# A change to a kernel

A Trainium2 kernel in raw Bass. Each change is traced through the code before it is run; then its result is given, and at the end why.

## The inputs

From the reference program:

~~~python
D_MODEL = 1024
BATCH = 1
SEQ = 256
DEPTH = 2
CHUNK = 64
N_META = 16
N_MIXERS = 2
EPS = 1e-6
GLA_HEADS = 4
GLA_KEY = D_MODEL // 2
GLA_DK = GLA_KEY // GLA_HEADS
GLA_DV = D_MODEL // GLA_HEADS
GLA_GATE_RANK = 16
GLA_TAU = 16.0
GLA_IN = 2 * GLA_KEY + 2 * D_MODEL
ATT_HEADS = 8
ATT_HEAD_DIM = D_MODEL // ATT_HEADS
KV_LATENT = 256
IDX_HEADS = 8
IDX_DIM = 64
TOPK_MAX = 256
Q_BLOCK = 128
DSA_IN = ATT_HEADS * ATT_HEAD_DIM + KV_LATENT + IDX_HEADS * IDX_DIM + IDX_DIM + IDX_HEADS
REL_BUCKETS = 32
REL_MAX_DIST = 128
D_FF = -(-(8 * D_MODEL) // (3 * 256)) * 256
N_GLA = (DEPTH + 1) // 2
N_DSA = DEPTH // 2
N_A = DEPTH // 2
N_B = DEPTH - N_A
LEFT_CHUNKS = 8
BAND = (LEFT_CHUNKS + 1) * CHUNK
PAD = LEFT_CHUNKS * CHUNK
D_RNN = D_MODEL
LRU_BLOCKS = 8
LRU_BW = D_RNN // LRU_BLOCKS
CONV_W = 4
LRU_C = 8.0
N_HEADS = 16
HEAD_DIM = D_MODEL // N_HEADS
MAX_REL = 2 * CHUNK
MIN_REL = -(CHUNK - 1)
NREL = MAX_REL - MIN_REL + 1
D_FF_2 = 4 * D_MODEL
def setup_inputs(seed=0):
    out = dict(first_inputs(seed))
    for name, value in second_inputs(seed + 1).items():
        if name != "x":
            out[name + "_2"] = value
    return out
def setup_inputs(seed=0):
    import zlib
    import numpy as np
    out = dict(_drawn_inputs(seed))
    spreads = {}
    factors = {'dsa_g_kv': 3.384,
     'a_b_gate_2': 8.0,
     'kv_norm_2': 4.582,
     'k_norm_2': 8.0,
     'b_norm_2': 8.0,
     'b_q_norm_2': 8.0,
     'b_rel_bias_2': 7.367}
    for name, (base, spread) in spreads.items():
        noise = np.random.default_rng([zlib.crc32(name.encode()), seed]).standard_normal(out[name].shape)
        drawn = base * np.exp(spread * noise) if base else spread * noise
        out[name] = __import__('jax').numpy.asarray(drawn.astype(out[name].dtype))
    for name, factor in factors.items():
        out[name] = (out[name] * factor).astype(out[name].dtype)
    return out
~~~

## The kernel

This version passes the check below. Parts that the changes do not touch are left out, as marked.

~~~python
from contextlib import ExitStack
import concourse.bass as bass
import numpy as np
from concourse import mybir
F32 = mybir.dt.float32
F32R = mybir.dt.float32r
BF16 = mybir.dt.bfloat16
ALU = mybir.AluOpType
ACT = mybir.ActivationFunctionType
AX = mybir.AxisListType
P = 128
D = 1024
KD = D // P
META = 16
SEQ = 256
T = META + SEQ
# ... lines 17 to 20 left out
GLA_HEADS, GLA_DK, GLA_DV, RANK = 4, 128, 256, 16
# ... lines 22 to 39 left out
LINE1 = 400
NEG_INADMISSIBLE = -1.0e38
NEG_TAKEN = -3.0e38
MASKED = -1.0e30
# ... lines 44 to 50 stand in the diff
          ("dsa_c", 3), ("dsa_qidx", 4), ("dsa_q", 4), ("uk", 2), ("uv", 2), ("dsa_q2nd", 4), ("dsa_out", 8),
          ("ffn1_in", 2 * FFT), ("ffn1_out", 3 * KD),
          ("lru_in", 18), ("lru_out", 8), ("mlp0_in", FF2T), ("mlp0_out", 4 * KD),
          ("k2", 8), ("q2", 8), ("v2", 8), ("o2", 8), ("mlp1_in", FF2T), ("mlp1_out", 4 * KD)]
LRU_IN = ["r0", "r1", "r2", "r3", "r4", "r5", "g0", "r6", "r7", "y0", "y1", "g1", "y2", "y3", "y4", "y5", "y6", "y7"]
LRU_BANK = {t: i for i, t in enumerate(t for t in LRU_IN if t[0] != "g")}
FIRST, UNITS = {}, 0
for _name, _n in PHASES:
    FIRST[_name] = UNITS
    UNITS += _n
MT_OF = [("k", 4), ("v", 8), ("q", 4), ("r", 8), ("gla_out", 8), ("ffn0_in", 44), ("ffn0_out", 8),
         ("dsa_c", 3), ("dsa_qidx", 4), ("dsa_q", 4), ("dsa_q2nd", 4), ("dsa_out", 8),
         ("ffn1_in", 44), ("ffn1_out", 8), ("lru_in", 16), ("lru_out", 8),
# ... lines 64 to 69 left out
COLS = {}
# ... lines 71 to 75 left out
    COLS[_name] = _c
    _c += _n
NCOLS = _c
# ... lines 79 to 105 left out
def skewed_biases(rel_bias, rel2):
# ... lines 107 to 109 left out
    bias2 = rel2[:, ::-1][:, at].transpose(1, 0, 2).copy()
# ... lines 111 to 119 left out
def build(nc, hT, weights, cols, w_a2, bias1_rows, bias2_rows, constants, outT):
    ctx = ExitStack()
    with ctx:
        def sb(name, shape, dt=F32):
# ... lines 124 to 130 stand in the diff
        h = sb("h", [P, KD, T])
        x_pad = sb("x_pad", [P, 32])
        x_hi_rows = sb("x_hi", [P, KD * ROW + 64], F32R)
        x_lo_rows = sb("x_lo", [P, KD * ROW + 64], F32R)
        x_pad_behind = sb("x_pad_behind", [P, 16])
        x_hi, x_lo = (Rows(tile, origin=-META) for tile in (x_hi_rows, x_lo_rows))
# ... lines 137 to 146 left out
        par = sb("par", [P, NCOLS])
# ... lines 148 to 176 left out
        dtot = get("dtot", [P, 4, len(CHUNKS)])
        k_tok = get("k_tok", [P, 2, GLA_HEADS * GLA_DK])
        v_tok = get("v_tok", [P, 2, D])
        S = get("S", [P, 2, GLA_HEADS, GLA_DV])
# ... lines 181 to 186 stand in the diff
        stack, get = region()
        gate_s = get("gate_s", [P, 2, T])
        up_s = get("up_s", [P, 2, T])
        silu_s = get("silu_s", [P, 2, T])
# ... lines 191 to 278 left out
        pa = [bank("pa0"), bank("pa1")]
        pt = bank("pt")
# ... lines 281 to 286 left out
        raw_loaded = [sem(f"raw_loaded{s}") for s in range(RING)]
        hi_ready = sem("hi_ready")
        lo_ready = sem("lo_ready")
        units_used = sem("units_used")
        acc_free = sem("acc_free")
        h_loaded = [sem(f"h_loaded{n}") for n in range(4)]
# ... lines 293 to 297 left out
        x_ready = sem("x_ready")
# ... lines 299 to 303 left out
        def s_(name):
            if name not in sems:
                sems[name] = sem(name)
            return sems[name]
# ... lines 308 to 312 left out
        def col(name, n=0):
            return par[:, COLS[name] + n:COLS[name] + n + 1]
        def dcol(name, n):
            return par[:, bass.ds(n + COLS[name], 1)]
        def tile_read(phase, n=0):
            return n + (MT[phase] + 1)
        NORMS = ["mix0", "ffn0", "mix1", "ffn1", "final", "mlp0", "att2", "mlp1"]
        NORM = {n: k for k, n in enumerate(NORMS)}
        XB = {"mix0": 0, "ffn0": 8, "mix1": 16, "ffn1": 24, "lru": 33, "mlp0": 42, "att2": 51, "mlp1": 60}
        block = ctx.enter_context(nc.Block())
# ... lines 323 to 335 stand in the diff
            sp.dma_start(con[:, :], constants).then_inc(in_loaded, 16)
            def reload_rings(first, stop):
                with sp.Fori(first, stop) as i:
                    for s in range(RING):
                        sp.wait_ge(lo_ready, i * RING + (s + 1 - RING))
                        sp.dma_start(w_raw[:, s, :], weights[bass.ds(i * RING + s, 1), :, :]
                                     .rearrange("a p n -> p (a n)")).then_inc(raw_loaded[s], 16)
            gate_units = [FIRST["lru_in"] + e for e, item in enumerate(LRU_IN) if item[0] == "g"]
            ring_a, ring_b = (gate_units[0] + RING) // RING, (gate_units[1] + RING) // RING + 1
            reload_rings(1, ring_a)
            for u in range(ring_a * RING, ring_b * RING):
                if u - RING in gate_units:
                    sp.wait_ge(units_used, u + 1 - RING)
                else:
                    sp.wait_ge(lo_ready, u + 1 - RING)
                sp.dma_start(w_raw[:, u % RING, :], weights[u, :, :]).then_inc(raw_loaded[u % RING], 16)
            reload_rings(ring_b, UNITS // RING)
            for u in range(UNITS // RING * RING, UNITS):
                sp.wait_ge(lo_ready, u + 1 - RING)
                sp.dma_start(w_raw[:, u % RING, :], weights[u, :, :]).then_inc(raw_loaded[u % RING], 16)
            for n0, n1 in ((0, 2), (2, 4), (4, 6), (6, 7), (7, 8)):
                sp.wait_ge(acc_free, tile_read("mlp1_out", n1 - 1))
                sp.dma_start(outT[:, n0:n1, :], h[:, n0:n1, META:T]).then_inc(s_("out_stored"), 16)
            sp.wait_ge(s_("out_stored"), 80)
        @block.gpsimd
        def _(pool):
            allt, xt = slice(0, T), slice(META, T)
            def add_squares(norm, tok):
                k = NORM[norm]
                two = norm == "final"
# ... lines 366 to 373 left out
                with pool.Fori(2, KD) as n:
                    pool.wait_ge(sq_ready, n + (KD * k + 1))
                    pool.wait_ge(sq_added, n + ((KD - 1) * k - 1))
                    pool.tensor_tensor(flat(sqsum[:, tok]), sq[:, bass.ds(n, 1), tok], flat(sqsum[:, tok]), ALU.add)\
                        .then_inc(sq_added, 1)
                    if two:
                        pool.wait_ge(s_("sqg_ready"), n + 1)
# ... lines 381 to 386 stand in the diff
            for n in (2, 3):
                pool.wait_ge(sq_ready, n + 1)
                pool.wait_ge(sq_added, n - 1)
                pool.tensor_tensor(sqsum[:, :], sqsum[:, :], sq[:, n, :], ALU.add).then_inc(sq_added, 1)
            for c, (lo, hi) in enumerate(CHUNKS):
                pool.wait_ge(s_("osq_ready"), c + 1)
                pairs = o_sq[:, :, lo:hi].rearrange("p (g two) t -> p g two t", two=2)
                pool.tensor_tensor(o_sq2[:, :, lo:hi], pairs[:, :, 0, :], pairs[:, :, 1, :], ALU.add)\
                    .then_inc(s_("osq_added"), 1)
            add_squares("ffn0", allt)
            add_squares("mix1", allt)
# ... lines 398 to 403 left out
            for norm in ("ffn1", "final"):
                add_squares(norm, xt)
# ... lines 406 to 409 left out
            for i in range(LATE_SQUARES):
                pool.wait_ge(s_("sq2_hi_ready"), i + 1)
                pool.tensor_tensor(sq2_lo[:, i % 4, :], sq2[:, i % 4, :], sq2_hi[:, i % 4, :].bitcast(F32),
                                   ALU.subtract).then_inc(s_("sq2_lo_ready"), 1)
# ... lines 414 to 423 left out
        def _(act):
            def split_hi(u, slot, turns):
                act.wait_ge(raw_loaded[slot], 16 * (turns + 1))
                if not (isinstance(u, int) and u < RING):
                    act.wait_ge(units_used, u - RING + 1)
                nc.scalar.copy(w_hi[:, slot, :], w_raw[:, slot, :]).then_inc(hi_ready, 1)
# ... lines 430 to 436 left out
            def make_x(gain, n, tok, hi=x_hi):
                nc.scalar.activation(hi[:, n, tok], h[:, n, tok], ACT.Copy, scale=col(gain, n)).then_inc(xhi_ready, 1)
# ... lines 439 to 441 left out
            def square(n, tok, dyn=False):
                nn = bass.ds(n, 1) if dyn else slice(n, n + 1)
                nc.scalar.activation(sq[:, nn, tok], h[:, nn, tok], ACT.Square).then_inc(sq_ready, 1)
            def root(norm, tok):
                act.wait_ge(stat_ready, NORM[norm] + 1)
                nc.scalar.activation(std[:, tok], stat[:, 0:tok.stop - tok.start], ACT.Sqrt, bias=eps[:, 0:1], scale=1.0 / D)\
                    .then_inc(std_ready, 1)
            def residual(phase, kunits, gain, tok, hi=x_hi):
                for n in range(KD):
# ... lines 451 to 453 left out
                    square(n, tok)
                    if gain:
                        make_x(gain, n, tok, hi)
                    if gain == "final_a":
# ... lines 458 to 460 left out
            allt, xt = slice(0, T), slice(META, T)
            st = slice(0, SEQ)
            def split_next(*units):
                for u in units:
# ... lines 465 to 484 stand in the diff
            for n in range(4):
                act.wait_ge(s_("z_ready"), n + 1)
                nc.scalar.activation(zabs[:, n, :], z[:, n, :], ACT.Abs).then_inc(s_("zabs_ready"), 1)
            act.wait_ge(s_("act_awake"), 1)
            nc.scalar.activation(spl[:, :], par[:, COLS["lam"]:COLS["lam"] + 8], ACT.Abs).then_inc(s_("lam_abs"), 1)
            split_next(10)
# ... lines 491 to 494 left out
            split_next(11)
# ... lines 496 to 499 left out
            split_next(12, 13, 14)
# ... lines 501 to 509 left out
            for c, (lo, hi) in enumerate(CHUNKS):
# ... lines 511 to 517 left out
                nc.scalar.activation(o_T[:, :, lo:hi], o_ps, ACT.Copy, scale=GLA_DK ** -0.5).then_inc(s_("o_copied"), 1)
# ... lines 519 to 524 left out
            def lead_gated(n):
                act.wait_ge(s_("gated"), n + 1)
                nc.scalar.copy(ga_hi[:, n, allt], o_T[:, n, :]).then_inc(s_("ga_hi_ready"), 1)
# ... lines 528 to 537 left out
            def gated_mlp(layer, tok):
                norm = f"ffn{layer}"
# ... lines 540 to 586 left out
            for n in range(2):
                act.wait_ge(s_("cn_ready"), n + 1)
                nc.scalar.copy(c_hi[:, n, :], c_T[:, n, :]).then_inc(s_("chi_ready"), 1)
# ... lines 590 to 600 left out
            for i in range(8):
# ... lines 602 to 607 left out
                nc.scalar.copy(kh[:, i, :], acc[i % 4][:, 0:T]).then_inc(s_("kh_copied"), 1)
# ... lines 609 to 611 left out
            for g in range(6):
# ... lines 613 to 622 left out
                nc.scalar.copy(vh[0:n, b, k * 512:(k + 1) * 512], acc[g % 4][0:n, :]).then_inc(s_("vh_copied"), 1)
            nc.scalar.copy(ident_r[:, :], ident).then_inc(s_("ident_r_ready"), 1)
            for m in range(2):
                ahead("dsa_q2nd", m)
            for t in range(2 * ATT_HEADS + 4):
                if 2 <= t < 2 * ATT_HEADS + 2:
# ... lines 629 to 633 left out
                    nc.scalar.copy(pt1[:, k % 2, 0:n], trans1[k % 2][:, 0:n]).then_inc(s_("pt1_ready"), 1)
# ... lines 635 to 644 left out
                if t >= 4 and t % 2 == 0:
                    hd = t // 2 - 2
                    act.wait_ge(s_("pv1"), 2 * hd + 2)
                    nc.scalar.copy(at_hi[:, hd, :], acc[hd % 4][:, 0:SEQ]).then_inc(s_("at_hi_ready"), 1)
            residual("dsa_out", 1, "norm_ffn1", xt, xs_hi)
            gated_mlp(1, xt)
            def split_lru(*numbers):
                for k in numbers:
                    u = FIRST["lru_in"] + k
                    split_hi(u, u % RING, u // RING)
# ... lines 655 to 661 stand in the diff
            nc.scalar.activation(std[:, xt], pa[0][:, 0:SEQ], ACT.Sqrt, bias=eps[:, 3:4], scale=1.0 / D)\
                .then_inc(s_("std_lru"), 1)
            act.wait_ge(stat_ready, NORM["final"] + 1)
            nc.scalar.activation(std_final[:, xt], stat[:, 0:SEQ], ACT.Sqrt, bias=eps[:, 0:1], scale=1.0 / D)\
                .then_inc(std_ready, 1)
            def first_tap(n):
                act.wait_ge(acc_free, tile_read("lru_in", LRU_BANK[f"r{n}"]))
                nc.scalar.activation(cv[:, n % 2, 0, :], rec[:, n, 0:SEQ], ACT.Identity, scale=col("conv_w", n),
                                     bias=col("conv_b", n)).then_inc(s_("tap0_ready"), 1)
            def gate(n):
                if n % 4 < 3:
                    act.wait_ge(s_("gate_psum"), 3 * (n // 4) + n % 4 + 1)
                else:
                    act.wait_ge(units_used, FIRST["lru_in"] + LRU_IN.index(f"g{n // 4}") + 1)
# ... lines 676 to 693 left out
            def gelu(first, stop):
                act.wait_ge(acc_free, tile_read("lru_in", LRU_BANK[f"y{stop - 1}"]))
                nc.scalar.activation(gelu_s[:, first:stop, :], gate2[:, first:stop, :], ACT.Gelu_apprx_tanh)\
                    .then_inc(s_("gelu_ready"), 1)
            def lead_out(n):
                act.wait_ge(s_("lru_mid"), n + 1)
                nc.scalar.copy(lr_hi[:, n, :], b_s[:, n, :]).then_inc(s_("lr_hi_ready"), 1)
# ... lines 701 to 774 left out
            def square2(i, src):
# ... lines 776 to 781 left out
                nc.scalar.copy(sq2_hi[:, i % 4, :], sq2[:, i % 4, :]).then_inc(s_("sq2_hi_ready"), 1)
            for m in range(KD):
# ... lines 784 to 790 left out
                if m == 0:
                    nc.scalar.copy(hsel[:, :], con[:, C_HSEL:C_HSEL + 16 * KD + P]).then_inc(s_("hsel_ready"), 1)
                if m == 5:
                    nc.scalar.copy(hbrd[:, :], con[:, C_HBRD:C_HBRD + D]).then_inc(s_("hbrd_ready"), 1)
# ... lines 795 to 798 left out
            def query_unit(m):
                ahead("q2", m)
                if m == 1:
                    act.wait_ge(s_("k2rs_ready"), 1)
                    nc.scalar.copy(k2rs_hi[:, :], k2rs[:, :]).then_inc(s_("k2rs_hi_ready"), 1)
# ... lines 804 to 811 left out
            def attention_step(t, cast=None):
                if 3 <= t < HEADS2 + 3:
# ... lines 814 to 818 left out
                    nc.scalar.copy(pt2[:, k % 2, 0:c], pt[:, 0:c]).then_inc(s_("pt2_ready"), 1)
# ... lines 820 to 831 left out
                if t >= 5 and t % 2:
                    m = (t - 5) // 2
                    act.wait_ge(s_("pv2"), 2 * m + 2)
                    nc.scalar.copy(o2_hi[:, m, st], acc[2 + m % 2][:, 0:SEQ]).then_inc(s_("o2_hi_ready"), 1)
# ... lines 836 to 862 left out
        def _(pe):
            def unit(u, slot, out, xh, xl, tok, first, last, ntiles=TILES, k0=0, gate=None):
                pe.wait_ge(lo_ready, u + 1)
                for n in range(ntiles):
                    if gate is not None:
                        pe.wait_ge(gate[0], gate[1] + k0 + n + 1)
                    wh = w_hi[:, slot, n * P:(n + 1) * P]
                    wl = w_lo[:, slot, n * P:(n + 1) * P]
# ... lines 871 to 875 left out
            def four(phase, k, mt, stride, i, xh, xl, tok, gate=None, kunits=1, ktail=TILES, norm=None, norm_at=0,
                     first_x=None):
                n = tok.stop - tok.start
                for j in range(4):
                    m = mt + j + (4 * i if stride else 0)
                    if not (isinstance(m, int) and m < 4):
                        pe.wait_ge(acc_free, m - 3)
                    for c in range(kunits):
                        b = FIRST[phase] + k + kunits * j + c
                        u = b + stride * i if stride else b
                        hi, lo = first_x if first_x and j == 0 else (xh, xl)
                        unit(u, b % RING, acc[j][:, 0:n], hi, lo, tok, c == 0, c == kunits - 1,
                             ktail if c == kunits - 1 else TILES, TILES * c, gate if j == 0 else None)
                    if norm and j == norm_at:
                        sum_squares(*norm)
            def sum_squares(norm, tok):
                if norm == "final":
                    pe.wait_ge(s_("sqg_added"), KD - 1)
                    nc.tensor.matmul(pa[0][:, 0:SEQ], ones[:, :], sqg_sum[:, tok], start=True, stop=True)\
                        .then_inc(s_("sumg_ready"), 1)
                pe.wait_ge(sq_added, (KD - 1) * (NORM[norm] + 1))
                nc.tensor.matmul(stat[:, 0:tok.stop - tok.start], ones[:, :], sqsum[:, tok], start=True, stop=True)\
                    .then_inc(stat_ready, 1)
            def residual(phase, xh, xl, tok, kunits, ktail, gate):
                for i in range(2):
                    four(phase, 0, MT[phase], 4 * kunits, i, xh, xl, tok, gate, kunits, ktail)
            allt, xt = slice(0, T), slice(META, T)
            st = slice(0, SEQ)
            def wait_later(norm):
                pe.wait_ge(x_ready, XB[norm] + KD + 1)
            pe.wait_ge(setup, 5)
            def keep_warm(out, count):
# ... lines 908 to 926 stand in the diff
                unit(u, u % RING, acc[k % 4][:, 0:T], x_hi, x_lo, allt, True, True)
                if k == 0:
                    pe.wait_ge(s_("a1_ready"), 1)
# ... lines 930 to 933 left out
            def project_r(k):
                pe.wait_ge(acc_free, tile_read("r", k - 2) if k >= 2 else tile_read("q", k))
                u = FIRST["r"] + k
                unit(u, u % RING, acc[k % 2][:, 0:T], x_hi, x_lo, allt, True, True)
            def tile_products(u, n, out, xh, xl):
                wh = w_hi[:, u % RING, n * P:(n + 1) * P]
                wl = w_lo[:, u % RING, n * P:(n + 1) * P]
                nc.tensor.matmul(out, wh, xh[:, n, allt], start=n == 0, stop=False)
                nc.tensor.matmul(out, wh, xl[:, n, allt], start=False, stop=False)
                return nc.tensor.matmul(out, wl, xh[:, n, allt], start=False, stop=n == TILES - 1)
# ... lines 944 to 1012 left out
            pe.wait_ge(lo_ready, u + 1)
# ... lines 1014 to 1020 left out
            pe.wait_ge(lo_ready, u + 1)
# ... lines 1022 to 1032 left out
            pe.wait_ge(lo_ready, u + 2)
# ... lines 1034 to 1044 left out
            def gated_mlp(layer, tok):
                norm = f"ffn{layer}"
                xh, xl = (xs_hi, xs_lo) if layer else (x_hi, x_lo)
                four(f"{norm}_in", 0, MT[f"{norm}_in"], 4, 0, xh, xl, tok, (x_ready, XB[norm]), norm=(norm, tok))
                if layer:
                    wait_later(norm)
# ... lines 1051 to 1100 left out
            for i in range(8):
                k, j = i // 4, i % 4
                u = FIRST["uk"] + k
                if j == 0:
                    pe.wait_ge(lo_ready, u + 1)
# ... lines 1106 to 1109 left out
                for c in range(2):
                    wh = w_hi[:, u % RING, (2 * j + c) * P:(2 * j + c + 1) * P]
                    wl = w_lo[:, u % RING, (2 * j + c) * P:(2 * j + c + 1) * P]
# ... lines 1113 to 1122 left out
            for g in range(6):
                k, b = g // 3, g % 3
                u = FIRST["uv"] + k
                if b == 0:
                    pe.wait_ge(lo_ready, u + 1)
# ... lines 1128 to 1133 left out
                for c in range(2):
                    wh = w_hi[:, u % RING, 4 * c * P:4 * (c + 1) * P]
                    wl = w_lo[:, u % RING, 4 * c * P:4 * (c + 1) * P]
# ... lines 1137 to 1188 left out
            for t in range(2 * ATT_HEADS + 2):
# ... lines 1190 to 1197 left out
                for n in HEADS_OUT_AFTER_STEP.get(t, ()):
                    pe.wait_ge(s_("at_ready"), max(n + 1, 5))
                    if n == 0:
                        pe.wait_ge(lo_ready, FIRST["dsa_out"] + 2)
                    for j in range(2):
                        u = FIRST["dsa_out"] + j
                        out = acc[0][:, j * SEQ:(j + 1) * SEQ]
                        wh = w_hi[:, u % RING, n * P:(n + 1) * P]
                        wl = w_lo[:, u % RING, n * P:(n + 1) * P]
# ... lines 1207 to 1219 left out
            for e, item in enumerate(LRU_IN):
                u, k = FIRST["lru_in"] + e, int(item[1])
                if item[0] != "g":
                    b = LRU_BANK[item]
                    pe.wait_ge(acc_free, MT["lru_in"] + b - 3)
# ... lines 1225 to 1232 left out
                pe.wait_ge(lo_ready, u + 1)
# ... lines 1234 to 1248 left out
            def out_products(u, slot, j, m, k, first, last):
                out = acc[m // 2][:, m % 2 * SEQ:(m % 2 + 1) * SEQ]
                wh = w_hi[:, slot, j * P:(j + 1) * P]
                wl = w_lo[:, slot, j * P:(j + 1) * P]
# ... lines 1253 to 1255 left out
            for k in range(4):
                u = FIRST["lru_out"] + k
                pe.wait_ge(lo_ready, u + 1)
                pe.wait_ge(s_("lr_ready"), k + 1)
                for m in range(KD):
                    if k == 0 and m % 2 == 0:
                        pe.wait_ge(acc_free, tile_read("lru_in", LRU_BANK["y4"] + m // 2))
                    ins = out_products(u, u % RING, m, m, k, k == 0, False)
                ins.then_inc(units_used, 1)
            for pair in range(4):
                u = FIRST["lru_out"] + 4 + pair
                pe.wait_ge(lo_ready, u + 1)
# ... lines 1268 to 1272 left out
            def first_units(ph, norm):
                u = FIRST[ph]
                pe.wait_ge(acc_free, MT[ph] - 4)
                pe.wait_ge(lo_ready, u + 2)
                for k in range(TILES):
                    pe.wait_ge(x_ready, XB[norm] + k + 1)
                    for j in range(2):
                        wh = w_hi[:, (u + j) % RING, k * P:(k + 1) * P]
                        wl = w_lo[:, (u + j) % RING, k * P:(k + 1) * P]
# ... lines 1282 to 1290 left out
            def relu_mlp(layer, norm):
# ... lines 1292 to 1296 left out
                wait_later(norm)
# ... lines 1298 to 1342 left out
            def value_unit(k):
                u = FIRST["v2"] + k
                pe.wait_ge(lo_ready, u + 1)
# ... lines 1346 to 1349 left out
                for c in range(4):
                    n = 4 * (k % 2) + c
                    wh = w_hi[:, u % RING, 2 * c * P:2 * (c + 1) * P]
                    wl = w_lo[:, u % RING, 2 * c * P:2 * (c + 1) * P]
# ... lines 1354 to 1456 left out
            def output_pair(n):
                pe.wait_ge(s_("o2_ready"), n + 1)
                if n == 0:
                    pe.wait_ge(s_("v2_copied"), KD)
                    pe.wait_ge(lo_ready, FIRST["o2"] + 2)
                for j in range(2):
                    u = FIRST["o2"] + j
                    out = acc[0][:, j * SEQ:(j + 1) * SEQ]
                    wh = w_hi[:, u % RING, n * P:(n + 1) * P]
                    wl = w_lo[:, u % RING, n * P:(n + 1) * P]
                    nc.tensor.matmul(out, wh, o2_hi[:, n, st], start=(n == 0 and j == 0), stop=False)
                    nc.tensor.matmul(out, wh, o2_lo[:, n, st], start=False, stop=False)
                    ins = nc.tensor.matmul(out, wl, o2_hi[:, n, st], start=False, stop=(n == KD - 1 and j == 1))
# ... lines 1470 to 1483 left out
                unit(u, u % RING, acc[j][:, 0:SEQ], o2_hi, o2_lo, st, True, True)
            relu_mlp(1, "mlp1")
        @block.vector
# ... lines 1487 to 1493 stand in the diff
                b = FIRST[phase] + k + AHEAD
                if stride == 0:
                    if b < UNITS:
# ... lines 1497 to 1502 left out
            def scaled(out, bank_ap, tok):
                return V.tensor_tensor(out, bank_ap, rstd[:, tok], ALU.mult).then_inc(acc_free, 1)
            def make_x_lo(gain, n, tok, first, hi=x_hi, lo=x_lo):
                dve.wait_ge(xhi_ready, first + n + 1)
                V.scalar_tensor_tensor(out=lo[:, n, tok], in0=h[:, n, tok], scalar=col(gain, n),
                                       in1=hi[:, n, tok].bitcast(F32), op0=ALU.mult, op1=ALU.subtract)\
                    .then_inc(x_ready, 1)
                if hi is xs_hi and n == KD - 1:
                    dve.wait_ge(xhi_ready, first + KD + 1)
                    V.scalar_tensor_tensor(out=xl_lo[:, n, tok], in0=h[:, n, tok], scalar=col(gain, n),
                                           in1=xl_hi[:, n, tok].bitcast(F32), op0=ALU.mult, op1=ALU.subtract)\
                        .then_inc(x_ready, 1)
            def inverse(norm, tok):
                dve.wait_ge(std_ready, NORM[norm] + 1)
                V.reciprocal(rstd[:, tok], std[:, tok]).then_inc(rstd_ready, 1)
                dve.wait_ge(rstd_ready, NORM[norm] + 1)
            def residual(phase, kunits, gain, norm, tok, hi=x_hi, lo=x_lo):
                n_tok = tok.stop - tok.start
                for n in range(KD):
# ... lines 1522 to 1526 left out
                    if gain:
                        make_x_lo(gain, n, tok, XB[norm], hi, lo)
            allt, xt = slice(0, T), slice(META, T)
# ... lines 1530 to 1533 left out
            V.memset(eps[:, 3:4], EPS * EPS).then_inc(setup, 1)
            V.memset(ones[:, :], 1.0).then_inc(setup, 1)
            V.memset(keep[:, :, :], 1.0).then_inc(s_("keep_set"), 1)
            dve.wait_ge(s_("keep_set"), 1)
# ... lines 1538 to 1565 stand in the diff
            for k in range(4):
                unit_done("k", k)
                scaled(k_T[:, k, :], acc[k][:, 0:T], allt)
                if k:
                    ahead("k", k)
            for k in range(8):
                unit_done("v", k)
                scaled(v_T[:, k, :], acc[k % 4][:, 0:T], allt)
# ... lines 1574 to 1578 left out
                elif k == 3:
                    dve.wait_ge(s_("ln_ready"), 1)
                    own_wait(dve, V.scalar_tensor_tensor(out=z[:, :, :], in0=z[:, :, :], scalar=0.0,
                                                         in1=zabs[:, :, :], op0=ALU.min, op1=ALU.subtract))
                    dve.wait_ge(s_("keep_set"), 1 + len(CHUNKS))
                elif k == 4:
# ... lines 1585 to 1593 left out
                elif k == 7:
                    dve.wait_ge(s_("kdec_ready"), 1)
                    V.tensor_tensor(k_T[:, :, :], k_T[:, :, :], ez[:, :, :], ALU.mult).then_inc(s_("kdec_done"), 1)
# ... lines 1597 to 1605 left out
            def add_state(c):
# ... lines 1607 to 1610 left out
                for g in range(GLA_HEADS):
# ... lines 1612 to 1616 left out
                    else:
                        V.scalar_tensor_tensor(out=S[:, c % 2, g, :], in0=S[:, 1 - c % 2, g, :],
                                               scalar=dtot[:, g, c:c + 1], in1=ps,
                                               op0=ALU.mult, op1=ALU.add).then_inc(s_("S_new"), 1)
# ... lines 1621 to 1632 left out
            own_wait(dve, V.tensor_scalar(coef[:, :], par[:, COLS["lam"]:COLS["lam"] + 8], -1.0, 0.0, ALU.mult, ALU.max))
            dve.wait_ge(s_("spl_ready"), 1)
            own_wait(dve, V.tensor_tensor(coef[:, :], coef[:, :], spl[:, :], ALU.add))
            own_wait(dve, V.tensor_scalar(coef[:, :], coef[:, :], -LRU_C, None, ALU.mult))
            own_wait(dve, V.tensor_scalar(coef_half[:, :], coef[:, :], -0.5, None, ALU.mult))
# ... lines 1638 to 1645 left out
            def gate_output(n):
                dve.wait_ge(s_("silu_r"), n + 1)
                V.scalar_tensor_tensor(out=o_T[:, n, :], in0=o_T[:, n, :], scalar=col("g_out", n), in1=r_T[:, n, :],
                                       op0=ALU.mult, op1=ALU.mult).then_inc(s_("output_gated"), 1)
# ... lines 1650 to 1652 left out
            def apply_scale(n):
                dve.wait_ge(s_("ors_spread"), n // 2 + 1)
                dve.wait_ge(s_("output_gated"), n + 1)
                V.tensor_tensor(o_T[:, n, :], o_T[:, n, :], spread_bank[n // 2][:, 0:T], ALU.mult).then_inc(s_("gated"), 1)
# ... lines 1657 to 1733 left out
            for k in range(3):
# ... lines 1735 to 1737 left out
                else:
                    V.tensor_tensor(kidx[0:IDX_DIM, :], acc[k][0:IDX_DIM, 0:T], rstd[0:IDX_DIM, :], ALU.mult)\
                        .then_inc(s_("kidx_ready"), 1)
                    V.tensor_tensor(widx_T[64:64 + IDX_HEADS, :], acc[k][64:64 + IDX_HEADS, META:T],
                                    rstd[64:64 + IDX_HEADS, xt], ALU.mult).then_inc(acc_free, 1)
                if k:
                    ahead("dsa_c", k)
            for k in range(4):
# ... lines 1746 to 1748 left out
                if k == 1:
                    dve.wait_ge(s_("cstd_ready"), 1)
                    own_wait(dve, V.reciprocal(std[:, :], std[:, :]))
                    for n in range(2):
                        V.scalar_tensor_tensor(out=c_T[:, n, :], in0=c_T[:, n, :], scalar=col("g_kv", n),
                                               in1=std[:, :], op0=ALU.mult, op1=ALU.mult).then_inc(s_("cn_ready"), 1)
            dve.wait_ge(s_("widx_psum"), 1)
            V.tensor_scalar(widx[:, :, :], pt[:, 0:2 * IDX_HEADS].rearrange("p (q h) -> p q h", q=2),
                            IDX_HEADS ** -0.5, None, ALU.mult).then_inc(s_("widx_done"), 1)
# ... lines 1758 to 1776 left out
            def take_top(qt, rounds):
                n = T if qt else T - P
                sc = score[:, qt, 0:n]
                for r in rounds:
# ... lines 1781 to 1786 left out
                    if r == TOPK // 8 - 1:
                        V.tensor_scalar(mask1[:, qt, 0:n], sc, 0.5 * (NEG_TAKEN + NEG_INADMISSIBLE), MASKED,
                                        ALU.is_gt, ALU.mult).then_inc(s_("mask1_ready"), 1)
            def logit_scaled(out, bank_ap):
                V.scalar_tensor_tensor(out=out, in0=bank_ap, scalar=float(P) ** -0.5, in1=rstd[:, xt],
                                       op0=ALU.mult, op1=ALU.mult).then_inc(acc_free, 1)
# ... lines 1793 to 1826 left out
            for t in range(2 * ATT_HEADS + 1):
# ... lines 1828 to 1845 left out
                if t:
# ... lines 1847 to 1849 left out
                    V.tensor_scalar(pn1[:, k % 2, 0:nk], pe1[:, k % 2, 0:nk], ri1[:, k:k + 1], None, ALU.mult)\
# ... lines 1851 to 1864 left out
                make_x_lo("norm_ffn1", m, xt, XB["ffn1"], xs_hi, xs_lo)
            gated_mlp(1, xt)
            def split_lru(*numbers):
                for k in numbers:
# ... lines 1869 to 1875 stand in the diff
            own_wait(dve, V.memset(rec[:, :, 0:3], 0.0))
            dve.wait_ge(s_("std_lru"), 1)
            own_wait(dve, V.reciprocal(rstd[:, xt], std[:, xt]))
            def evict(item):
                n, b = int(item[1]), LRU_BANK[item]
                unit_done("lru_in", LRU_IN.index(item))
                out = rec[:, n, 3:SEQ + 3] if item[0] == "r" else gate2[:, n, :]
                scaled(out, acc[b % 4][:, 0:SEQ], xt)
            def tap(k, n):
                if k == 1:
                    dve.wait_ge(acc_free, tile_read("lru_in", LRU_BANK[f"r{n}"]))
# ... lines 1887 to 1890 left out
                V.scalar_tensor_tensor(out=out, in0=rec[:, n, k:k + SEQ], scalar=col("conv_w", n + 8 * k),
                                       in1=cv[:, n % 2, (k - 1) % 2, :], op0=ALU.mult, op1=ALU.add)\
# ... lines 1893 to 1897 left out
            def normalise(*tiles):
                for n in tiles:
                    V.scalar_tensor_tensor(out=h[:, n, xt], in0=h[:, n, xt], scalar=col("norm_final", n),
                                           in1=rstd_final[:, xt], op0=ALU.mult, op1=ALU.mult).then_inc(s_("final_h"), 1)
            def gate_input(half):
# ... lines 1903 to 1905 left out
                V.tensor_tensor(b_s[:, q, :], gsig[:, q, SEQ:2 * SEQ], xc[:, q, :], ALU.mult).then_inc(s_("ix"), 1)
# ... lines 1907 to 1913 left out
            def drive(half):
# ... lines 1915 to 1917 left out
                V.tensor_tensor(b_s[:, q, :], b_s[:, q, :], t_s[:, q, :], ALU.mult).then_inc(s_("driven"), 1)
            def source(n):
                dve.wait_ge(s_("driven"), n // 4 + 1)
                dve.wait_ge(s_("a_ready"), n + 1)
                V.scalar_tensor_tensor(out=b_s[:, n, :], in0=a_s[:, n, :], scalar=1.0, in1=b_s[:, n, :],
                                       op0=ALU.add, op1=ALU.mult).then_inc(s_("sourced"), 1)
# ... lines 1924 to 1927 left out
            def gate_recurrence(n):
                dve.wait_ge(s_("scanned"), n + 1)
                dve.wait_ge(s_("gelu_ready"), 1 if n < 4 else 2)
                V.tensor_tensor(b_s[:, n, :], t_s[:, n, :], gelu_s[:, n, :], ALU.mult).then_inc(s_("lru_mid"), 1)
# ... lines 1932 to 2048 left out
            def relu_mlp(layer, norm):
                base = FF2T * layer
                ph = f"mlp{layer}_in"
                def trail(n, j):
                    dve.wait_ge(s_("m_hi_ready"), n + (base + 1))
                    V.tensor_tensor(m_lo[:, bass.ds(n, 1), :], y2_s[:, j % 2:j % 2 + 1, :],
                                    m_hi[:, bass.ds(n, 1), :].bitcast(F32), ALU.subtract).then_inc(s_("m_ready"), 1)
                def turn(i):
                    for j in range(4):
                        unit_done(ph, j, 4, i)
                        V.scalar_tensor_tensor(out=y_s[:, j % 2, :], in0=acc[j][:, 0:SEQ], scalar=0.0, in1=rstd[:, xt],
                                               op0=ALU.max, op1=ALU.mult).then_inc(acc_free, 1)
# ... lines 2061 to 2074 left out
            own_wait(dve, V.tensor_tensor(gkq[:, :], col("k_norm"), col("q_norm"), ALU.mult))
# ... lines 2076 to 2088 left out
            def scale_key(m):
                dve.wait_ge(s_("k2rs_spread"), m + 1)
                V.scalar_tensor_tensor(out=k2[:, m, :], in0=k2[:, m, :], scalar=gkq[:, 0:1], in1=pa[m % 2][:, 0:SEQ],
                                       op0=ALU.mult, op1=ALU.mult).then_inc(s_("k2n_ready"), 1)
# ... lines 2093 to 2165 left out
def pack(w):
    k, m = w.shape
    return w.reshape(k // P, P, m // P, P).transpose(2, 0, 1, 3)
def units(tiles):
    n = tiles.shape[0] // TILES
    return tiles.reshape(n, TILES, P, P).transpose(0, 2, 1, 3).reshape(n, P, TILES * P)
def weight_stream(inp):
    out = np.zeros((UNITS, P, TILES * P), np.float32)
    def put(phase, tiles):
        flat = tiles.reshape(-1, P, P)
        u = units(flat)
        out[FIRST[phase]:FIRST[phase] + len(u)] = u
    def padded(w, cols):
        p = np.zeros((w.shape[0], cols), np.float32)
        p[:, :w.shape[1]] = w
        return p
    g = inp["gla_w_in"][0]
    put("q", pack(g[:, 0:512]))
# ... lines 2184 to 2190 stand in the diff
        both = np.stack([w[:FFT], w[FFT:]], axis=1)
        put(f"ffn{layer}_in", both)
        w = pack(inp["ffn_w_out"][layer])
        full = np.zeros((KD, 3 * TILES, P, P), np.float32)
# ... lines 2195 to 2198 left out
    small = np.concatenate([d[:, s1:s2], padded(d[:, s3:], P)], axis=1)
    put("dsa_c", pack(small))
    put("dsa_qidx", pack(d[:, s2:s3]))
    put("dsa_q", pack(d[:, 0:s1])[0:4])
    put("dsa_q2nd", pack(d[:, 0:s1])[4:])
    put("uk", inp["dsa_w_uk"][0].reshape(2 * ATT_HEADS, P, P))
    put("uv", inp["dsa_w_uv"][0].reshape(2, 4, 2, P, P).transpose(0, 2, 1, 3, 4))
    put("dsa_out", pack(inp["dsa_w_out"][0]))
    w = pack(inp["a_w_in_2"][0])
    gates = inp["a_w_gate_2"][0].reshape(8, P, 2, P).transpose(0, 2, 1, 3).reshape(2, TILES, P, P)
    put("lru_in", np.stack([gates[int(t[1])] if t[0] == "g" else w[int(t[1]) + (KD if t[0] == "r" else 0)]
# ... lines 2210 to 2224 left out
    def put(name, v):
        v = np.asarray(v).reshape(-1, P).T
        c[:, COLS[name]:COLS[name] + v.shape[1]] = v
# ... lines 2228 to 2248 left out
    inp = {k: np.asarray(v) for k, v in inputs.items()}
# ... lines 2250 to 2275 left out
~~~

## The check

Each version is built for the chip and then run in the instruction-level simulator with its race detector on. The run must end, and the outputs must be finite and agree with the reference within bounds. A version can fail by a data race, a semaphore race, a deadlock, NaN or inf, wrong values, a read of memory that it has not written, or a refusal by the build. The simulator fills memory that was never written with NaN and refuses most reads of bytes that still belong to an earlier tile.

## Change 1, to the kernel above

~~~diff
--- before.py
+++ after.py
@@ -44,7 +44,7 @@
 NO_LOGIT = 3.0e38
 TILES = 8
 RING = 4
-WARM_UP = 14
+WARM_UP = 7
 AHEAD = 3
 PHASES = [("a1", 1), ("k", 4), ("v", 8), ("q", 4), ("r", 8), ("gla_out", 8),
           ("ffn0_in", 2 * FFT), ("ffn0_out", 3 * KD),
@@ -124,7 +124,6 @@
             return ctx.enter_context(nc.sbuf_tensor(name, shape, dt))
         def sem(name):
             return ctx.enter_context(nc.semaphore(name))
-        HALF = TILES // 2 * P
         w_raw = sb("w_raw", [P, RING, TILES * P])
         w_hi = sb("w_hi", [P, RING, TILES * P], F32R)
         w_lo = sb("w_lo", [P, RING, TILES * P], F32R)
@@ -181,6 +180,8 @@
         o_T = get("o_T", [P, KD, T])
         o_sq = get("o_sq", [P, KD, T])
         o_sq2 = z
+        a1_raw = o_T[:, 0, 0:TILES * RANK].rearrange("p (n r) -> p n r", r=RANK)
+        a1_w = o_sq[:, :, 0:P]
         o_std = get("o_std", [P, T])
         o_rs = get("o_rs", [P, T])
         stack.close()
@@ -323,13 +324,13 @@
         @block.sync
         def _(sp):
             sp.dma_start(par[:, :], cols).then_inc(s_("par_loaded"), 16)
-            sp.dma_start(w_raw[:, 0, 0:HALF], weights[0, :, 0:HALF]).then_inc(s_("first_raw"), 16)
+            sp.dma_start(o_T[:, 0, 0:TILES * RANK], weights[0, :, 0:TILES * RANK]).then_inc(raw_loaded[0], 16)
             for quarter in range(4):
                 n = slice(2 * quarter, 2 * quarter + 2)
                 sp.dma_start(h[:, n, :], hT[:, n, :]).then_inc(h_loaded[quarter], 16)
-                if quarter == 0:
-                    sp.dma_start(w_raw[:, 0, HALF:], weights[0, :, HALF:]).then_inc(raw_loaded[0], 16)
-            for u in range(1, RING):
+                if quarter == 1:
+                    sp.dma_start(w_raw[:, 1, :], weights[1, :, :]).then_inc(raw_loaded[1], 16)
+            for u in range(2, RING):
                 sp.dma_start(w_raw[:, u, :], weights[u, :, :]).then_inc(raw_loaded[u], 16)
             sp.wait_ge(s_("a2_cleared"), 1)
             sp.dma_start(a2[0:RANK, :], w_a2).then_inc(in_loaded, 16)
@@ -381,6 +382,7 @@
                         pool.wait_ge(s_("sqg_added"), n - 1)
                         pool.tensor_tensor(flat(sqg_sum[:, tok]), sqg[:, bass.ds(n, 1), tok], flat(sqg_sum[:, tok]),
                                            ALU.add).then_inc(s_("sqg_added"), 1)
+            pool.memset(a1_w, 0.0).then_inc(s_("a1_cleared"), 1)
             pool.memset(a2[:, :], 0.0).then_inc(s_("a2_cleared"), 1)
             pool.wait_ge(sq_ready, 2)
             pool.tensor_tensor(sqsum[:, :], sq[:, 0, :], sq[:, 1, :], ALU.add).then_inc(sq_added, 1)
@@ -465,20 +467,19 @@
                     split_hi(u, u % RING, u // RING)
             act.wait_ge(setup, 1)
             nc.scalar.copy(spl[:, 0:1], eps[:, 0:1]).then_inc(s_("act_awake"), 1)
-            act.wait_ge(s_("first_raw"), 16)
-            nc.scalar.copy(w_hi[:, 0, 0:HALF], w_raw[:, 0, 0:HALF]).then_inc(s_("first_hi"), 1)
             act.wait_ge(s_("par_loaded"), 16)
             act.wait_ge(setup, 5)
             for n in range(KD):
                 act.wait_ge(h_loaded[n // 2], 16)
                 make_x("norm_mix0", n, allt)
-                if n == 1:
-                    act.wait_ge(raw_loaded[0], 16)
-                    nc.scalar.copy(w_hi[:, 0, HALF:], w_raw[:, 0, HALF:]).then_inc(hi_ready, 1)
-            for u in (1, 2):
-                split_next(u)
-                for n in range(4 * u - 4, 4 * u):
-                    square(n, allt)
+                if n == 3:
+                    for early in range(3):
+                        square(early, allt)
+                    split_next(1)
+            square(3, allt)
+            split_next(2)
+            for n in range(4, KD):
+                square(n, allt)
             split_next(3, 4)
             root("mix0", allt)
             split_next(5, 6, 7, 8, 9)
@@ -655,7 +656,7 @@
             def pass_gates(k):
                 u = FIRST["lru_in"] + k
                 act.wait_ge(raw_loaded[u % RING], 16 * (u // RING + 1))
-                act.wait_ge(hi_ready, u)
+                act.wait_ge(hi_ready, u - 1)
                 act.nop().then_inc(hi_ready, 1)
             split_lru(3)
             act.wait_ge(s_("sumg_ready"), 1)
@@ -908,19 +909,14 @@
                 for _ in range(count):
                     nc.tensor.matmul(out[:, 0:P], ones[:, :], ones[:, :], start=True, stop=True)
             keep_warm(pt, WARM_UP)
+            pe.wait_ge(lo_ready, 1)
             for n in range(TILES):
-                if n == 0:
-                    pe.wait_ge(s_("first_lo"), 1)
-                elif n == TILES // 2:
-                    pe.wait_ge(lo_ready, 1)
-                pe.wait_ge(x_ready, n + 1)
-                wh = w_hi[:, 0, n * P:(n + 1) * P]
-                wl = w_lo[:, 0, n * P:(n + 1) * P]
-                nc.tensor.matmul(pa[0][:, 0:T], wh, x_hi[:, n, allt], start=(n == 0), stop=False)
-                nc.tensor.matmul(pa[0][:, 0:T], wh, x_lo[:, n, allt], start=False, stop=False)
-                ins = nc.tensor.matmul(pa[0][:, 0:T], wl, x_hi[:, n, allt], start=False, stop=(n == TILES - 1))
+                pe.wait_ge(h_loaded[n // 2], 16)
+                ins = nc.tensor.matmul(pa[0][:, 0:T], a1_w[:, n, :], h[:, n, :], start=(n == 0), stop=(n == TILES - 1))
+                if n == 3:
+                    keep_warm(pt, 3)
             ins.then_inc(units_used, 1)
-            four("k", 0, 0, 0, 0, x_hi, x_lo, allt, norm=("mix0", allt), norm_at=1)
+            four("k", 0, 0, 0, 0, x_hi, x_lo, allt, (x_ready, 0), norm=("mix0", allt), norm_at=1)
             for k in range(8):
                 u = FIRST["v"] + k
                 pe.wait_ge(acc_free, MT["v"] + k - 3)
@@ -1487,7 +1483,7 @@
         def _(dve):
             V = nc.vector
             def split_lo(u, slot):
-                dve.wait_ge(hi_ready, u + 1)
+                dve.wait_ge(hi_ready, u)
                 V.tensor_tensor(w_lo[:, slot, :], w_raw[:, slot, :], w_hi[:, slot, :].bitcast(F32), ALU.subtract)\
                     .then_inc(lo_ready, 1)
             def ahead(phase, k, stride=0, i=0):
@@ -1538,28 +1534,27 @@
             for lo, hi in CHUNKS:
                 V.memset(keep[:, :, lo:lo + 1], 0.0).then_inc(s_("keep_set"), 1)
             dve.wait_ge(s_("par_loaded"), 16)
+            dve.wait_ge(raw_loaded[0], 16)
+            dve.wait_ge(s_("a1_cleared"), 1)
+            gain = par[:, COLS["norm_mix0"]:COLS["norm_mix0"] + KD].rearrange("p (n a) -> p n a", a=1)
+            V.tensor_tensor(a1_w[:, :, 0:RANK], a1_raw, gain.to_broadcast([P, KD, RANK]), ALU.mult).then_inc(lo_ready, 1)
             own_wait(dve, V.tensor_tensor(par[:, COLS["final_a"]:COLS["final_a"] + 8],
                                           par[:, COLS["norm_final"]:COLS["norm_final"] + 8],
                                           par[:, COLS["a_norm"]:COLS["a_norm"] + 8], ALU.mult))
             def split_next(*units):
                 for u in units:
                     split_lo(u, u % RING)
-            dve.wait_ge(s_("first_hi"), 1)
-            V.tensor_tensor(w_lo[:, 0, 0:HALF], w_raw[:, 0, 0:HALF], w_hi[:, 0, 0:HALF].bitcast(F32), ALU.subtract)                .then_inc(s_("first_lo"), 1)
             for n in range(KD):
                 make_x_lo("norm_mix0", n, allt, 0)
-                if n == 2:
-                    dve.wait_ge(hi_ready, 1)
-                    V.tensor_tensor(w_lo[:, 0, HALF:], w_raw[:, 0, HALF:], w_hi[:, 0, HALF:].bitcast(F32),
-                                    ALU.subtract).then_inc(lo_ready, 1)
-            split_next(1, 2)
+                if n == 3:
+                    split_next(1)
+            split_next(2)
             dve.wait_ge(sq_ready, 8)
             own_wait(dve, V.tensor_tensor(sq[:, 4:6, :], sq[:, 4:6, :], sq[:, 6:8, :], ALU.add))
             own_wait(dve, V.tensor_tensor(sq[:, 4, :], sq[:, 4, :], sq[:, 5, :], ALU.add))
-            split_next(3)
             dve.wait_ge(sq_added, 3)
             V.tensor_tensor(sqsum[:, :], sqsum[:, :], sq[:, 4, :], ALU.add).then_inc(sq_added, KD - 4)
-            split_next(4)
+            split_next(3, 4)
             inverse("mix0", allt)
             unit_done("a1", 0)
             V.tensor_tensor(a1_T[:, :], pa[0][:, 0:T], rstd[:, :], ALU.mult).then_inc(s_("a1_ready"), 1)
@@ -1869,7 +1864,7 @@
                     u = FIRST["lru_in"] + k
                     split_lo(u, u % RING)
             def pass_gates(k):
-                dve.wait_ge(hi_ready, FIRST["lru_in"] + k + 1)
+                dve.wait_ge(hi_ready, FIRST["lru_in"] + k)
                 dve.wait_ge(lo_ready, FIRST["lru_in"] + k)
                 dve.nop().then_inc(lo_ready, 1)
             split_lru(3)
@@ -2184,7 +2179,7 @@
     put("k", pack(g[:, 512:1024]))
     put("v", pack(g[:, 1024:2048]))
     put("r", pack(g[:, 2048:3072]))
-    put("a1", pack(padded(inp["gla_w_a1"][0], P)))
+    out[FIRST["a1"], :, :TILES * RANK] = inp["gla_w_a1"][0].reshape(TILES, P, RANK).transpose(1, 0, 2).reshape(P, -1)
     put("gla_out", pack(inp["gla_w_out"][0]))
     for layer in range(2):
         w = pack(inp["ffn_w_in"][layer])
~~~

### Trace

1. The hunks in order.
- `WARM_UP` goes from 14 to 7: fewer matmuls into `pt`.
- `HALF` is removed.
- `a1_raw` is a view of `o_T[:, 0, 0:128]`, and `a1_w` is `o_sq[:, :, 0:128]`.
- SP: unit 0 becomes a [128,128] load into `o_T` on `raw_loaded[0]`. Unit 1 loads after h quarter 1, then units 2 and 3.
- Pool: `memset(a1_w)` increments `a1_cleared`.
- ACT: unit 0 is no longer split, and the order of squares and of splits 1 and 2 changes.
- ACT `pass_gates` waits for `u - 1`.
- PE: a1 is one fp32 matmul per tile of `a1_w` with `h`, with three warm matmuls in the middle. `four("k")` gains a gate.
- DVE: `split_lo` waits for `u`. `a1_w` is formed with a `lo_ready` increment. The order of splits changes, and `pass_gates` waits one less.
- Host: new packing of unit 0.

2. Count of `hi_ready`. Unit 0 no longer increments it, so after `split_hi` of unit u the value is u. `split_lo(u)` waits for u: unit 1 at 1, unit 4 at 4, the last unit at UNITS-1. In ACT `pass_gates`, units 1 to u-1 have incremented, total u-1, which matches `act.wait_ge(hi_ready, u - 1)`; its nop makes u. DVE then waits for `FIRST["lru_in"] + k`, which is u. An unchanged wait on `hi_ready` would matter, but none is printed. The count closes.

3. Count of `lo_ready`. The `a1_w` product ends in `.then_inc(lo_ready, 1)`, so unit 0 still gives 1 and unit u gives u+1. DVE order is unit 0, 1 (after x tile 3), 2, 3, 4. PE waits 1 for a1, then 2, 3, 4, 5 through `pe.wait_ge(lo_ready, u + 1)`. These match.

4. Can the reload of slot 0 race with the first load on the shared semaphore? SP at i=1, s=0 waits `lo_ready >= 4 + 1 - 4 = 1`. That increment follows DVE's `wait_ge(raw_loaded[0], 16)`, so the first 16 is complete before the second DMA starts. ACT's split of unit 4 waits for 32. No one reads `w_raw[:, 0]` for unit 0 any more, and `w_hi[:, 0]` and `w_lo[:, 0]` are first written by unit 4. The Trainium skill warns that two DMAs in flight on one semaphore can fill each other's count; here only one is in flight.

5. Slot reuse. `split_hi(4)` waits `units_used >= 1`, given by the last a1 matmul. `split_hi(5)` waits 2, the first k unit. DVE's `split_lo(4)` waits `hi_ready >= 4`, which lies behind ACT's wait. Slot 1 in `w_raw` is reloaded only at `lo_ready >= 2`, after both ACT and DVE have read it. Ordered.

6. Who writes the bytes of `a1_w` before PE reads them? Pool clears all [128, 8, 128]. DVE waits `a1_cleared >= 1` and `raw_loaded[0] >= 16`, then writes columns 0 to 15. PE waits `lo_ready >= 1`. Columns 16 to 127 are zero through Pool -> DVE -> PE. The Pool memset has no wait ahead of it, so it cannot be held. The raw read is of `o_T[:, 0, 0:128]`, exactly what the DMA fills, and 128 <= T = 272.

7. Can other early writes land in `o_T` or `o_sq`? Both are separate `get` allocations in one region. The later region (`gate_s`, `up_s`) is used in the gated MLP, after GLA. `o_sq2 = z` is another buffer. GLA's own writes to `o_T` come with `o_copied`, after ACT has passed `units_used` waits such as split 5 (value 2), which follow the a1 matmuls and the DVE product. That also orders the later `o_sq` writes. Some region lines are left out, but nothing printed reuses these two this early.

8. Operands. `a1_w[:, n, :]` is F32 [128,128] with unit step, `h[:, n, :]` is F32 [128,272], and the output is 272 fp32 columns, 1088 bytes of the 2048-byte bank. Both sides of the matmul share F32, as the `ones` and `sqsum` matmul does. Each h tile is covered by `pe.wait_ge(h_loaded[n // 2], 16)`: n=0 is quarter 0, n=3 quarter 1, n=7 quarter 3. The DVE product has shape [128,8,16] on all three operands; `gain` is [128,8,1] broadcast with step 0. It has two SBUF inputs, both from partition 0. Pool's memset is on SBUF, which is legal.

9. Do the three `keep_warm(pt, 3)` matmuls break the open group in `pa[0]`? They use `start=True` on `pt`. The Trainium skill's PSUM page says such a start clears the bits of the 2 KiB bank it writes only. `pa0` and `pt` are separate `bank(...)` allocations, so the partial sum stays. No printed reader touches `pt` at this time.

10. Values. Host: `reshape(8, 128, 16).transpose(1, 0, 2).reshape(128, 128)` puts w[128n+p, r] at row p, column 16n+r. `rearrange("p (n r) -> p n r", r=16)` recovers it. `gain[p, n]` is column `COLS["norm_mix0"] + n`, the same as `col("norm_mix0", n)`. The sum of w times gain times h equals the old sum of w times x. `a1_T` still multiplies by `rstd`. Rows 16 to 127 come out 0. The rest of stream unit 0 is unread. Scaling the weight instead of h changes only rounding.

11. x and its gate. PE no longer waits for `x_ready` in a1. `four("k", ..., (x_ready, 0))` makes j=0 wait n+1 for each tile, 1 to 8. Units j=1 to 3 come after 8. `x_ready` comes from DVE after `xhi_ready`, so x_hi is covered too. The hazard closes at `pe.wait_ge(gate[0], gate[1] + k0 + n + 1)`.

12. Squares. ACT order is 0, 1, 2 (at n=3), split 1, make_x 4 to 7, square 3, split 2, squares 4 to 7. The squares still run in index order, so Pool's waits 2, 3, 4 on `sq_ready` name tiles 0-1, 2, 3. DVE waits 8 before combining tiles 4 to 7. `sq_added` is 3 from Pool plus 4 from DVE, 7, and `sum_squares` waits 7. DVE's final sqsum add still waits `sq_added >= 3`.

13. Could the new order deadlock? DVE at x tile 3 waits `hi_ready >= 1`; ACT gives it after squares 0 to 2, needing, beyond `setup` and `par_loaded`, only `raw_loaded[1]` and h. DVE split 2 needs ACT's split 2, which has no DVE wait before it but those on `setup`. PE's j=1 needs `lo_ready` 3, reached before DVE's `sq_ready` wait. `stat` needs 7, reached before DVE splits 3 and 4. Split 4 needs unit 4 loaded and `units_used` 1, both earlier on PE. ACT reaches `root` after splits 3 and 4, and DVE's `inverse` follows. SP's wait `a2_cleared` follows Pool's new memset, which never blocks. No cycle.

14. Later write of `h` against PE's new read: the residual writes come long after `units_used` 1, which DVE itself awaits in `unit_done("a1", 0)`. Removed semaphores `first_raw`, `first_hi` and `first_lo` have no printed user left, nor has `HALF`. Semaphores fall by three and rise by one.

15. Weighing. No fault is found. The riskiest new access is PE's read of `a1_w` in borrowed `o_sq`, closed by `pe.wait_ge(lo_ready, 1)` behind DVE's `a1_cleared` and `raw_loaded[0]` waits. Residual doubt lies in left-out lines: region layout and any unprinted `hi_ready` wait. The forecast is a pass.

Verdict before the run: it passes the check (chance of passing: 88 in 100).

### Result

The version passed the check. It also gave the right result on a Trainium2 chip.

## Why change 1 passed

A near version deadlocked:

~~~text
DeadlockException: Deadlock detected!
simulate(): machine quiescent with 7 timeline(s) still parked — deadlock:
  Core 0: DVE waits for ACT, ACT waits for DVE.
  The program has branches, so an instruction said to be still to come may never run.
  Core 0: DVE is stuck at I-11310 (EventSemaphore, just before kernel.py:1886): hi_ready (Sem104) is 207 and must be >= 208. ACT I-1438 (TensorCopy, kernel.py:431) would add 1, but comes 2 instructions after I-1435, where ACT is stuck; 125 more instructions would add to it.
[cut]
~~~

From that version to this one:

~~~diff
--- before.py
+++ after.py
@@ -1865,5 +1865,5 @@
                     split_lo(u, u % RING)
             def pass_gates(k):
-                dve.wait_ge(hi_ready, FIRST["lru_in"] + k + 1)
+                dve.wait_ge(hi_ready, FIRST["lru_in"] + k)
                 dve.wait_ge(lo_ready, FIRST["lru_in"] + k)
                 dve.nop().then_inc(lo_ready, 1)
~~~

The easiest place to break was the count of `hi_ready`. Unit 0 is no longer split by ACT, so after unit u the semaphore holds u instead of u + 1. Three waits have to drop by one: `dve.wait_ge(hi_ready, u)` in `split_lo`, `act.wait_ge(hi_ready, u - 1)`, and DVE's `dve.wait_ge(hi_ready, FIRST["lru_in"] + k)`. `lo_ready` keeps its count, because the `a1_w` product increments it for unit 0.

Before the change, ACT's two halves of unit 0 gave one increment, which made the old `+ k + 1` right. In the near version DVE's `pass_gates` kept it. The printed sizes put `FIRST["lru_in"]` at 196, so g1, entry 11 of `LRU_IN`, is unit 207. Its nop brings the count to 207, while DVE asks for 208. The message reports exactly that. The missing increment is a later ACT `TensorCopy`, likely the split of unit 208, and ACT is stuck before it, waiting for DVE. For g0, unit 202, the wait of 203 could be met by unit 203's split, so it passed. The deciding rule comes from the code and the message: a wait may ask only for increments that do not themselves depend on what the waiter issues after that wait.

`a1_w` is ordered by `a1_cleared`, `raw_loaded[0]` and PE's `lo_ready` wait.

The trace in hindsight. The forecast was right. Step 2 decided it: it recounted `hi_ready` as u after unit u and matched it to all three lowered waits, DVE's `pass_gates` among them. Steps 3, 6 and 13 support it.

One clause of step 13 is wrong: of the two things that split 4 needs, only `units_used` 1 comes from PE. Unit 4 is loaded by SP, behind its `lo_ready` wait of 1. The step's conclusion stands.

Step 7 rested partly on left-out lines about the shared region, and step 15 left open "any unprinted `hi_ready` wait". The simulator pass closes both doubts for the simulator; the separately reported right result on a chip agrees. Step 2 did not work out what a wait left one too high would do: g0 passes late and g1 hangs.

To carry over. When a change removes one increment from a running semaphore count, recompute every wait on that semaphore, including pass-through helpers used much later, since a wait left one too high can pass at one site and deadlock at the next.
